# A change to a kernel

A Trainium2 kernel in raw Bass. Each change is traced through the code before it is run; then its result is given, and at the end why.

## The inputs

From the reference program:

~~~python
D_MODEL = 1024
BATCH = 1
SEQ = 512
DEPTH = 1
DEC_BATCH = 8
DEC_SEQ = 8
PAST_LEN = 2048
PAGE_SIZE = 128
N_HEADS = 8
HEAD_DIM = 128
HD_ATT = N_HEADS * HEAD_DIM
ATT_SCALE = HEAD_DIM ** -0.5
N_IDX_HEADS = 8
IDX_DIM = 64
IDX_SCALE = IDX_DIM ** -0.5 * N_IDX_HEADS ** -0.5
TOPK_MAX = 256
Q_BLOCK = 32
N_BUCKETS = 32
MAX_DISTANCE = 128
CHUNK = 128
SG_GROUPS = 8
SG_GROUP_DIM = 128
D_SG = SG_GROUPS * SG_GROUP_DIM
D_FF = 2816
CONV_W = 3
EPS = 1e-6
IN_SPLIT_SIZES = (HD_ATT, HD_ATT, HD_ATT, N_IDX_HEADS * IDX_DIM, N_IDX_HEADS, IDX_DIM, D_SG, D_SG, D_MODEL, D_MODEL)
W_IN_COLS = sum(IN_SPLIT_SIZES)
kernel_name = 'hybrid_dsa_gmlp_convffn_step'
_drawn_inputs = setup_inputs
def setup_inputs(seed: int = 0) -> dict:
    key = jax.random.key(seed)
    ks = jax.random.split(key, 24)
    f32 = jnp.float32
    n_pages = PAST_LEN // PAGE_SIZE
    n_used = DEC_BATCH * n_pages
    n_phys = n_used + n_used // 4
    def nrm(k, shape, scale=1.0):
        return jax.random.normal(k, shape, f32) * scale
    page_table = jax.random.permutation(ks[6], n_phys)[:n_used].reshape(DEC_BATCH, n_pages).astype(jnp.int32)
    return {
        'x_prompt': nrm(ks[0], (BATCH, SEQ, D_MODEL)),
        'x_sample': nrm(ks[1], (DEC_BATCH, DEC_SEQ, D_MODEL)),
        'cache_k': nrm(ks[2], (DEPTH, n_phys, PAGE_SIZE, N_HEADS, HEAD_DIM)),
        'cache_v': nrm(ks[3], (DEPTH, n_phys, PAGE_SIZE, N_HEADS, HEAD_DIM)),
        'cache_idx_k': nrm(ks[4], (DEPTH, n_phys, PAGE_SIZE, IDX_DIM)),
        'state_ffn_conv': nrm(ks[5], (DEPTH, DEC_BATCH, CONV_W - 1, 2 * D_FF)),
        'page_table': page_table,
        'rel_bias': nrm(ks[7], (N_BUCKETS, N_HEADS), 0.5),
        'norm_mix_g': 1.0 + nrm(ks[8], (DEPTH, D_MODEL), 0.05),
        'w_in': nrm(ks[9], (DEPTH, D_MODEL, W_IN_COLS), D_MODEL ** -0.5),
        'sg_norm_g': 1.0 + nrm(ks[10], (DEPTH, D_SG), 0.05),
        'sg_w_s': nrm(ks[11], (DEPTH, SG_GROUPS, CHUNK, CHUNK), CHUNK ** -0.5),
        'sg_b': 1.0 + nrm(ks[12], (DEPTH, SG_GROUPS, CHUNK), 0.05),
        'w_branch_a': nrm(ks[13], (DEPTH, HD_ATT, D_MODEL), HD_ATT ** -0.5),
        'w_branch_b': nrm(ks[14], (DEPTH, D_SG, D_MODEL), D_SG ** -0.5),
        'w_out': nrm(ks[15], (DEPTH, D_MODEL, D_MODEL), D_MODEL ** -0.5),
        'norm_ffn_g': 1.0 + nrm(ks[16], (DEPTH, D_MODEL), 0.05),
        'w_up': nrm(ks[17], (DEPTH, D_MODEL, 2 * D_FF), D_MODEL ** -0.5),
        'ffn_conv_w': nrm(ks[18], (DEPTH, CONV_W, 2 * D_FF), CONV_W ** -0.5),
        'ffn_conv_b': nrm(ks[19], (DEPTH, 2 * D_FF), 0.01),
        'w_down': nrm(ks[20], (DEPTH, D_FF, D_MODEL), D_FF ** -0.5),
        'norm_final_g': 1.0 + nrm(ks[21], (D_MODEL,), 0.05),
    }
def setup_inputs(seed=0):
    import zlib
    import numpy as np
    out = dict(_drawn_inputs(seed))
    spreads = {}
    factors = {'sg_b': 3.138, 'ffn_conv_b': 8.0}
    for name, (base, spread) in spreads.items():
        noise = np.random.default_rng([zlib.crc32(name.encode()), seed]).standard_normal(out[name].shape)
        drawn = base * np.exp(spread * noise) if base else spread * noise
        out[name] = jnp.asarray(drawn.astype(out[name].dtype))
    for name, factor in factors.items():
        out[name] = (out[name] * factor).astype(out[name].dtype)
    return out
~~~

## The kernel

This version passes the check below. Parts that the changes do not touch are left out, as marked.

~~~python
import math
from contextlib import ExitStack
import numpy as np
import concourse.bass as bass
from concourse import mybir
F32 = mybir.dt.float32
F32R = mybir.dt.float32r
I32 = mybir.dt.int32
ALU = mybir.AluOpType
ACT = mybir.ActivationFunctionType
AX_X = mybir.AxisListType.X
P = 128
D = 1024
KT = D // P
TP = 512
NB_, NS = 8, 8
# ... lines 17 to 19 left out
R = 5
H, HD = 8, 128
IDX = 64
PAGE, NPAGES = 128, 16
# ... lines 24 to 31 left out
EPS = 1e-6
# ... lines 33 to 37 left out
BIASW = 384
# ... lines 39 to 89 left out
def hybrid_kernel(nc, x_prompt, x_sample, cache_k, cache_v, cache_idx_k, state_ffn_conv, page_table, rel_bias,
# ... lines 91 to 103 left out
        def add(self, *name):
            self.slots[name] = (self.fills, self.fills % self.banks, self.fills // self.banks)
            self.fills += 1
    class Pairs:
        def __init__(self):
            self.uses, self.at, self.slots = [0, 0], 0, {}
        def add(self, *name, at=None):
            at = self.at if at is None else at
            self.slots[name] = (at, self.uses[at])
# ... lines 113 to 118 stand in the diff
            + [('gb', c) for c in range(4, 8)] + [('su', c) for c in range(6)] + rows(2, 3)
            + [('su', c) for c in range(6, 8)])
    side_at, todo = {}, list(side)
    def steps(tile):
        return KT if tile[0] == 'sv' else 2 * KT
# ... lines 124 to 135 left out
    for place in places:
        n = quota(place)
        whole = place[:3] if place[0] == 'K' else place
        side_at.setdefault(whole, [])
        part_at[place] = []
        while n and todo:
            m = min(n, steps(todo[0]) - step)
            part_at[place].append((todo[0], step, step + m))
            n, step = n - m, step + m
            if step == steps(todo[0]):
# ... lines 146 to 161 stand in the diff
    for r in range(1, 4):
        for h in range(H):
            single.add('ps', r, h)
# ... lines 165 to 267 left out
    with ctx:
        def at(name, off, words, dt=F32, rows=P):
            return nc.alloc_sbuf_tensor_at(name, [rows, words], dt, offset=ARENA + 4 * off)
        def blocks(a, n):
            return a.rearrange("p (n c) -> p n c", n=n)
        BLK = KT * T
# ... lines 274 to 288 left out
        ST = at("ST", o_st, 120)
        VT = at("VT", o_vt, 200)
        ones = at("ones", o_ones, P)
        PTAB = at("PTAB", o_ptab, NB_ * NPAGES, I32, 1)
# ... lines 293 to 298 left out
        R2 = at("R2", o_r2, 4608)
# ... lines 300 to 317 left out
        xn1 = Act("xn1", o_xh, o_xl)
        xn2 = Act("xn2", o_xl, o_x)
# ... lines 320 to 324 left out
        xT0 = blocks(at("xT0", o_x, BLK)[:, :], KT)
        xT1 = blocks(at("xT1", o_xh, BLK)[:, :], KT)
        xT2 = blocks(at("xT2", o_xl, BLK)[:, :], KT)
        SQ = [blocks(at(f"SQ{i}", o, BLK)[:, :], KT) for i, o in enumerate((o_xh, o_r1, o_x))]
# ... lines 329 to 347 left out
        def const(name, rows=P):
            o, w = COFF[name]
            return CST[0:rows, o:o + w]
        ident = const('ident')
        XL = blocks(R1[:, 0:5120], 5)
        BV = blocks(R1[:, 5120:8192], H)
        RBB = blocks(R1[0:32, 8192:9216], H)
        VR = blocks(R1[:, 9216:9472], 2)
# ... lines 356 to 361 stand in the diff
        IQSW = blocks(R3[:, 1792:2048], 4)
        IKN = [R3[:, 2048 + 512 * i:2560 + 512 * i].rearrange("p (j a d) -> p j a d", j=4, a=2) for i in range(4)]
        IKT = [R3[:, 4096 + 512 * i:4608 + 512 * i] for i in range(2)]
# ... lines 365 to 367 left out
        IKNEW = blocks(ST[:, 0:32], 4)
        RLN = ST[:, 32:64]
        TMP32 = blocks(ST[:, 64:96], 4)
# ... lines 371 to 413 left out
        YO = blocks(R1[:, 0:1024 * R], R)
        MX = [ST[:, 24 + 16 * i:28 + 16 * i] for i in range(2)]
        NM = [ST[:, 28 + 16 * i:32 + 16 * i] for i in range(2)]
# ... lines 417 to 422 stand in the diff
        def S_(name):
            if name not in sems:
                sems[name] = ctx.enter_context(nc.semaphore(name))
            return sems[name]
# ... lines 427 to 435 left out
        def bank(*n):
            return PS[:, 4 + single.slots[n][1], :]
        def pbank(*n):
            return PS[:, 2 * pair.slots[n][0]:2 * pair.slots[n][0] + 2, :]
# ... lines 440 to 443 left out
        def filled(e, *n):
            if n in single.slots:
                e.wait_ge(single_filled, single.slots[n][0] + 1)
            else:
                at, use = pair.slots[n]
                e.wait_ge(pair_filled[at], use + 1)
        def drained(e, *n):
            if n in single.slots:
                e.wait_ge(single_drained[single.slots[n][1]], single.slots[n][2] + 1)
            else:
                at, use = pair.slots[n]
                e.wait_ge(pair_drained[at], use + 1)
        def claim(e, *n):
            if n in single.slots:
                _, k, use = single.slots[n]
                if use:
                    e.wait_ge(single_drained[k], use)
            else:
                k, use = pair.slots[n]
                if use:
                    e.wait_ge(pair_drained[k], use)
        def drains(*n):
            return single_drained[single.slots[n][1]] if n in single.slots else pair_drained[pair.slots[n][0]]
        def width(r):
            return P if r < 4 else TS
# ... lines 469 to 492 left out
        def chunk_words(name):
            return {'ikw': 72 * KT, 'dn': 11 * P}.get(name[0], 256 * KT)
# ... lines 495 to 501 stand in the diff
            n, c = chunks[name][0], chunk_words(name)
            e.wait_ge(S_("high_ready"), n + 1)
            e.tensor_tensor(WL[n % NW][:, 0:c], W[n % NW][:, 0:c], WH[n % NH][:, 0:c].bitcast(F32),
                            ALU.subtract).then_inc(low_count[name][0], 1)
        def down_splits(c):
            return (4 + c,) if c < 2 else (2 * c + 2, 2 * c + 3) if c < 7 else ()
        def split_after(split):
            first, seen = {}, set()
            for n, (name, tile) in enumerate(chunk_list):
# ... lines 511 to 522 left out
            def after(*tile):
                for n in first.get(tile, ()):
                    if n + 1 < len(chunk_list):
                        split(*chunk_list[n + 1][0])
# ... lines 527 to 540 left out
        def load_keys(e, G, n):
            key_freed(e, G, n)
            kp, a = n // 2, n % 2
            e.indirect_dma_start(out=KH[(n + 2) % 4], out_offset=None,
                                 in_=cache_k[0].rearrange("n (k r) h d -> (n k) (r h d)", r=2),
                                 in_offset=bass.IndirectOffsetOnAxis(ap=KROW[:, 16 * G + kp:16 * G + kp + 1], axis=0),
                                 element_offset=2 * D * a).then_inc(key_in[n % 4], 16)
        @block.sync
        def _(sp):
            w_in_v = w_in[0].rearrange("(k p) n -> p k n", p=P)
            def load_chunk(name):
                n = chunks[name][0]
                slot = n % NW
                if n >= NW:
                    chunk_used(sp, n - NW)
                kind, i = name[0], (name[1] if len(name) > 1 else 0)
                dst = blocks(W[slot][:, :], KT)
                if kind in ('iq', 'q', 'k', 'v', 'sv', 'su', 'gb', 'ga'):
                    c = COL[kind] + 256 * i
                    sp.dma_start(dst, w_in_v[:, :, c:c + 256]).then_inc(weights_in[slot], 16)
                elif kind == 'ikw':
                    d = W[slot][:, 0:576].rearrange("p (k c) -> p k c", k=KT)
                    sp.dma_start(d[:, :, 0:64], w_in_v[:, :, COL['ik']:COL['ik'] + 64]).then_inc(weights_in[slot], 16)
                    sp.dma_start(d[:, :, 64:72], w_in_v[:, :, COL['iw']:COL['iw'] + 8]).then_inc(weights_in[slot], 16)
                elif kind in ('wb', 'wa', 'out'):
                    m = {'wb': w_branch_b, 'wa': w_branch_a, 'out': w_out}[kind]
                    sp.dma_start(dst, m[0].rearrange("(k p) n -> p k n", p=P)[:, :, 256 * i:256 * i + 256])\
                        .then_inc(weights_in[slot], 16)
                elif kind == 'up':
                    u = w_up[0].rearrange("(k p) n -> p k n", p=P)
                    for a in range(2):
                        sp.dma_start(dst[:, :, 128 * a:128 * a + 128], u[:, :, FF * a + P * i:FF * a + P * i + P])\
                            .then_inc(weights_in[slot], 16)
                else:
                    c, kh = name[1:]
                    u = w_down[0].rearrange("(k p) n -> p k n", p=P)
                    sp.dma_start(blocks(W[slot][:, 0:1408], 11), u[:, 11 * kh:11 * kh + 11, P * c:P * c + P])\
                        .then_inc(weights_in[slot], 16)
            sp.dma_start(CST[:, 0:NKEPT], consts[:, 0:NKEPT]).then_inc(S_("ident_in"), 16)
# ... lines 580 to 595 stand in the diff
                             bass.AP(page_table.tensor, NPAGES * bb, [[0, 32], [4 * NPAGES, 2], [1, NPAGES]]))\
                    .then_inc(S_("rows_in"), 16)
            sp.wait_ge(S_("table_in"), 16)
            for s in range(16):
                if s >= 4:
                    for name in {4: [('q', 0), ('q', 1), ('q', 2)], 8: [('q', 3)], 12: [('k', 0)]}.get(s, ()):
                        load_chunk(name)
                    filled(sp, 't', s - 4)
                idx_pages(sp, s, 0)
                if s == 7:
# ... lines 606 to 608 left out
                    sp.dma_start(x_scr[0], xT0).then_inc(S_("x_out"), 16)
# ... lines 610 to 684 left out
            for r in range(R):
# ... lines 686 to 688 left out
                sp.dma_start(dst, YO[0:width(r), r, :]).then_inc(S_("y_stored"), 16)
            sp.wait_ge(S_("stored_sp"), 48)
            sp.wait_ge(S_("y_stored"), 16 * R)
        @block.gpsimd
        def _(pool):
            steps = [0]
            def link(ins):
                steps[0] += 1
                ins.then_inc(S_("pool_step"), 1)
                pool.wait_ge(S_("pool_step"), steps[0])
            link(pool.memset(IKPAD[64:128, 0, :], 0.0))
            link(pool.memset(IKPAD[0:64, 1, :], 0.0))
            link(pool.memset(IQB[:, :, :], 0.0))
            pool.memset(ones[:, :], 1.0).then_inc(S_("ones_set"), 1)
            pool.wait_ge(S_("ones_set"), 1)
# ... lines 704 to 709 stand in the diff
                idx_pages(pool, s, 1)
            pool.wait_ge(S_("rows_in"), 64)
            pool.wait_ge(S_("consts_in"), 16)
            link(pool.tensor_copy(RB[:, 32:64], PROW[:, :]))
            link(pool.tensor_scalar(RB[:, 32:64], RB[:, 32:64], 64.0, const('lane')[:, 0:1], ALU.mult, ALU.add))
            link(pool.tensor_copy(KROW[:, :], RB[:, 32:64]))
            drained(pool, 'bias', H - 1)
            link(pool.memset(Vn[64:128, :], 0.0))
            pool.dma_start(bias_scr, BV).then_inc(S_("bias_out"), 16)
            pool.wait_ge(S_("bias_out"), 16)
            pool.dma_start(BT, bass.AP(bias_scr.tensor, 127, [[H * BIASW - 1, P], [BIASW, H], [1, 256]]))\
                .then_inc(S_("bt_in"), 16)
            for g in range(2):
                for j in range(4):
                    for b in range(4):
                        pool.dma_start(NBr[32 * j + 8 * b:32 * j + 8 * b + 8, g, :],
                                       bass.AP(bias_scr.tensor, 127 + (4 * g + j) * BIASW,
                                               [[H * BIASW - 1, 8], [1, 136]])).then_inc(S_("nbr_in"), 16)
            drained(pool, 'ikw')
# ... lines 729 to 736 left out
            pool.memset(ST[:, 110:111], 0.0).then_inc(S_("iqb_ready"), 1)
# ... lines 738 to 748 left out
            for r in range(R):
# ... lines 750 to 753 left out
                pool.dma_start(dst, KO[r % 2][0:width(r), :]).then_inc(S_(f"k_stored{r % 2}"), 16)
# ... lines 755 to 790 left out
            pool.memset(ST[0:1, 110:111], 0.0).then_inc(S_("new_keys_ready"), 1)
# ... lines 792 to 813 left out
            for g in range(8):
                drained(pool, 'sgs', g)
                pool.tensor_tensor(obT[:, g, :], obT[:, g, :], TMPS[g % 2], ALU.mult).then_inc(S_("ob_whole"), 1)
            for c in range(8):
                drained(pool, 'wb', c)
                pool.tensor_tensor(mT[:, c, :], mT[:, c, :], TMPS[c % 2], ALU.add)\
# ... lines 820 to 826 stand in the diff
            squares_sum(1)
            filled(pool, 'rms', 1, 1)
            pool.wait_ge(S_("stored_pool"), 48)
# ... lines 830 to 854 left out
        def _(pe):
            def done(ins, *n):
                ins.then_inc(single_filled if n in single.slots else pair_filled[pair.slots[n][0]], 1)
            def split(name, width, nk=KT):
                n = chunks[name][0]
                pe.wait_ge(*low_count[name])
                return (blocks(WH[n % NH][:, 0:nk * width], nk), blocks(WL[n % NW][:, 0:nk * width], nk))
            def products(out, wts, cols, x, k, n, tokens, first, last):
                hi, lo = wts
# ... lines 864 to 873 stand in the diff
                        last = products(ptile(*name)[0:m, a, :], wts, cols, x, k, k,
                                        slice(HALF * a, HALF * a + HALF), k == 0, k == KT - 1)
                done(last, *name)
# ... lines 877 to 888 stand in the diff
                    last = pe.matmul(bank('rms', i, a)[:, 0:HALF], ones[:, :], SQ[i][:, k, HALF * a:HALF * a + HALF],
                                     start=(k == 0), stop=(k == KT - 1))
                    if k == KT - 1:
                        done(last, 'rms', i, a)
            def row_tile(kind, c, r, first=0, last=KT):
                hi, lo = split((kind, c), 256)
                if first == 0:
                    claim(pe, kind, c, r)
                out, t = pbank(kind, c, r)[0:width(r), 0, 0:256], slice(P * r, P * r + width(r))
# ... lines 898 to 903 left out
            def column_tile(kind, c, first=0, last=2 * KT):
                wts = split((kind, c // 2), 256)
                if first == 0:
                    claim(pe, kind, c)
                for n in range(first, last):
                    a, k = n // KT, n % KT
                    end = products(ptile(kind, c)[:, a, :], wts, column(c), xn1, k, k,
                                   slice(HALF * a, HALF * a + HALF), k == 0, k == KT - 1)
                if last == 2 * KT:
                    done(end, kind, c)
# ... lines 914 to 922 stand in the diff
                    for i in range(4):
# ... lines 924 to 945 stand in the diff
            for m in range(4):
                last = pe.matmul(bank('iqsw')[:, 64 * m:64 * m + 64], const('swap'), iqT[:, m, TP:T],
                                 start=True, stop=True)
            done(last, 'iqsw')
            drained(pe, 'ikw')
            for i, (a, b) in enumerate(((0, TP), (TP, T))):
                claim(pe, f'ikd{i}')
                done(pe.matmul(bank(f'ikd{i}')[:, 0:b - a], const('dup', 72), IKW[0:72, a:b], start=True, stop=True),
# ... lines 954 to 1145 left out
            for c in range(8):
                project3(('out', c), split(('out', c // 2), 256), column(c), mg,
                         (lambda k: pe.wait_ge(S_("mg_split"), k + 1)) if c == 0 else None)
                if c == 0:
                    pe.wait_ge(S_("state_in"), 32)
                    for q in range(2):
                        claim(pe, 'state', q)
                        for i in range(4 if q == 0 else 2):
                            n = 64 if (q, i) == (1, 1) else P
                            last = pe.transpose(bank('state', q)[:, P * i:P * i + n], SRAW[0:n, 4 * q + i, :],
                                                ident[0:n, 0:n])
                        done(last, 'state', q)
            rms_sum(1, 0)
            rms_sum(1, 7)
            for f in range(FB):
# ... lines 1161 to 1167 stand in the diff
                    claim(pe, 'dn', c)
                for a in range(2):
                    out, t = ptile('dn', c)[:, a, :], slice(HALF * a, HALF * a + HALF)
                    for k in range(11):
# ... lines 1172 to 1174 left out
                        pe.matmul(out, hi[:, k, :], gated(n, 0)[:, t], start=(n == 0), stop=False)
# ... lines 1176 to 1181 left out
            for c, kh in DOWN:
                down(c, kh)
                if (c, kh) == (1, 1):
                    pe.wait_ge(S_("conv_rows"), FB)
                    for q in range(2):
                        claim(pe, 'ho', q)
                        for i in range(4 if q == 0 else 3):
                            n = 4 * q + i
                            src = HCP if n == 0 else HCS[:, P * (n - 1):min(P * n, 704)]
                            m = src.shape[-1]
                            last = pe.transpose(bank('ho', q)[0:m, P * i:P * i + P], src, ident)
                        done(last, 'ho', q)
# ... lines 1194 to 1200 stand in the diff
                        last = pe.transpose(bank('y', r, q)[0:width(r), P * i:P * i + P],
                                            YN[:, 4 * q + i, P * r:P * r + width(r)], ident)
                    done(last, 'y', r, q)
        @block.scalar
        def _(act):
            def split_high(*name):
                n, value = chunks[name]
                act.wait_ge(weights_in[n % NW], value)
                if n >= NH:
                    chunk_used(act, n - NH)
                c = chunk_words(name)
                act.activation(WH[n % NH][:, 0:c], W[n % NW][:, 0:c], ACT.Copy).then_inc(S_("high_ready"), 1)
            def square(i, kind, c):
                if kind:
                    drained(act, kind, c)
                act.activation(SQ[i][:, c, :], xT[i][:, c, :], ACT.Square).then_inc(S_("squares_act"), 1)
            def root(i):
                drained(act, 'rms', i, 0)
                drained(act, 'rms', i, 1)
                act.activation(RS[i], RS[i], ACT.Sqrt).then_inc(S_("rms_root"), 1)
            def high(x, k, ready, value, signal):
                act.wait_ge(S_(ready), value)
                act.activation(x.hi_block(k), x.whole_block(k), ACT.Copy).then_inc(S_(signal), 1)
            after = split_after(split_high)
            def side_tile(*tile):
# ... lines 1226 to 1237 left out
                act.activation(dst, src, {'sv': ACT.Copy, 'su': ACT.Gelu_apprx_tanh}.get(kind, ACT.Sigmoid))\
# ... lines 1239 to 1242 left out
                for tile in side_at.get(place, ()):
                    side_tile(*tile)
            def query(c):
# ... lines 1246 to 1269 stand in the diff
            k = 0
            for r in range(1, 4):
                for h in range(H):
# ... lines 1273 to 1278 left out
            for s in range(18):
                if s < 16:
# ... lines 1281 to 1283 left out
                    act.activation(IKT[s % 2], bank('t', s), ACT.Copy).then_inc(drains('t', s), 1)
# ... lines 1285 to 1297 left out
            act.wait_ge(S_("bias_out"), 16)
            for c in range(8):
                after('k', c)
                filled(act, 'k', c)
                act.activation(halves(kT[:, c, :]), ptile('k', c), ACT.Copy).then_inc(drains('k', c), 1)
            for r in range(R):
                for q in range(2):
# ... lines 1305 to 1307 left out
                    act.activation(KO[r % 2][0:width(r), 512 * q:512 * q + 512], bank('kt', r, q)[0:width(r)],
                                   ACT.Copy).then_inc(drains('kt', r, q), 1)
            def prompt_exp(h):
                act.wait_ge(S_("max_ready"), h + 1)
                for r in range(4):
                    n, o = P * (r + 1), SP_OFF[r]
                    last = act.activation(L[h % 2][:, o:o + n], L[h % 2][:, o:o + n], ACT.Exp,
                                          bias=NM[h % 2][:, r:r + 1], accum_out=SU[h % 2][:, r:r + 1])
                last.then_inc(S_("exp_done"), 1)
            for c in range(4):
# ... lines 1318 to 1325 left out
                for r in range(R):
# ... lines 1327 to 1330 left out
                    act.activation(dst, pbank('v', c, r)[0:width(r), 0, 0:256], ACT.Copy).then_inc(drains('v', c, r), 1)
            for h in range(H + 1):
                if h:
# ... lines 1334 to 1336 left out
                    act.activation(oaT[:, h - 1, 0:TP], bank('pv', h - 1), ACT.Copy).then_inc(drains('pv', h - 1), 1)
                if h < H:
# ... lines 1339 to 1341 left out
                    for r in range(4):
                        filled(act, 'pt', h, r)
                        act.activation(PT[:, 0:r + 1, P * r:P * r + P], blocks(bank('pt', h, r), 4)[:, 0:r + 1, :],
                                       ACT.Copy).then_inc(drains('pt', h, r), 1)
# ... lines 1346 to 1363 left out
            for G in range(2):
# ... lines 1365 to 1367 left out
                for g in range(2):
                    act.activation(LS[:, g, :], LS[:, g, :], ACT.Exp, bias=NM[0][:, g:g + 1],
                                   accum_out=SU[0][:, g:g + 1]).then_inc(S_("sample_exp"), 1)
# ... lines 1371 to 1387 left out
            for g in range(8):
                act.activation(oa.hi_block(g), oa.whole_block(g), ACT.Copy).then_inc(S_("oa_high"), 1)
# ... lines 1390 to 1398 left out
            act.activation(SS, SS, ACT.Sqrt).then_inc(S_("sv_root"), 1)
            after('wa', 6)
            filled(act, 'wa', 7)
            for g in range(8):
                high(ob, g, "ob_whole", g + 1, "ob_high")
            for c in range(8):
                after('wb', c)
                high(mg, c, "merged", c + 1, "mg_high")
            for c in range(8):
                after('out', c)
# ... lines 1409 to 1415 stand in the diff
            for f in range(FB):
                for k in range(2):
                    after('up', f, k)
# ... lines 1419 to 1422 left out
                    hp, pt = HPb[f % 2][k], pbank('up', f, k)
# ... lines 1424 to 1433 left out
                    act.activation(CB[f % 2][k], hp[:, 2:594], ACT.Identity, bias=VT[:, 156 + fb:157 + fb],
                                   scale=VT[:, 112 + fb:113 + fb]).then_inc(S_("tap2_done"), 1)
# ... lines 1436 to 1451 left out
        def _(dve):
            steps = [0]
            def link(ins):
                steps[0] += 1
                ins.then_inc(S_("dve_step"), 1)
                dve.wait_ge(S_("dve_step"), steps[0])
            def low(x, k, ready, value, signal):
                dve.wait_ge(S_(ready), value)
# ... lines 1460 to 1475 stand in the diff
                    dve.scalar_tensor_tensor(dst[:, k, :], xT[i][:, k, :], VT[:, gcol + k:gcol + k + 1], RS[i],
                                             ALU.mult, ALU.mult).then_inc(S_("xn_whole"), 1)
# ... lines 1478 to 1500 stand in the diff
            filled(dve, 'iqsw')
            dve.tensor_copy(IQSW, blocks(bank('iqsw')[:, 0:256], 4)).then_inc(drains('iqsw'), 1)
# ... lines 1503 to 1517 left out
            dve.tensor_tensor(TMP32, blocks(bank('iwrep')[:, 0:32], 4),
                              const('hmask')[:, None, :].broadcast_to([P, 4, 8]), ALU.mult).then_inc(drains('iwrep'), 1)
# ... lines 1520 to 1533 left out
            for r in range(1, 4):
                n, o = P * (r + 1), SP_OFF[r]
                for h in range(H):
# ... lines 1537 to 1540 left out
                    else:
                        dve.wait_ge(S_("relu_used"), k)
                        dve.scalar_tensor_tensor(MS[:, o:o + n], RL[k % 2][:, 0:n], IWS[:, r, h:h + 1],
                                                 MS[:, o:o + n], ALU.mult, ALU.add).then_inc(S_("relu_used"), 1)
# ... lines 1545 to 1550 left out
            for kc in range(4):
                filled(dve, 'ss', kc)
                rows, o = slice(TS * (kc // 2), TS * (kc // 2) + TS), 512 * (kc % 2)
                dve.tensor_copy(S[rows, o:o + 512], pbank('ss', kc)[rows, 0, :]).then_inc(drains('ss', kc), 1)
# ... lines 1555 to 1572 left out
            def sample_mask():
# ... lines 1574 to 1589 left out
                dve.tensor_tensor(MASK[TS:P, 1024:1024 + TS].rearrange("p (b t) -> p b t", b=8),
                                  const('newblock')[TS:P, :].rearrange("p (b t) -> p b t", b=8),
                                  M8[:, None, :].broadcast_to([TS, 8, 8]), ALU.add).then_inc(S_("sample_mask"), 1)
            def prompt_max(h):
                for r in range(4):
# ... lines 1595 to 1597 left out
                    dve.tensor_tensor_reduce(out=L[h % 2][:, o:o + n], in0=bank('pl', h, r)[:, 0:n], in1=MB[:, o:o + n],
                                             scale=1.0, scalar=MARK, op0=ALU.add, op1=ALU.max,
                                             accum_out=MX[h % 2][:, r:r + 1]).then_inc(drains('pl', h, r), 1)
                drained(dve, 'pl', h, 3)
                dve.tensor_scalar(NM[h % 2], MX[h % 2], -1.0, None, ALU.mult).then_inc(S_("max_ready"), 1)
# ... lines 1603 to 1619 left out
            for G in range(2):
# ... lines 1621 to 1671 left out
                dve.tensor_scalar(NM[0][:, 0:2], MX[0][:, 0:2], -1.0, None, ALU.mult).then_inc(S_("sample_max"), 1)
# ... lines 1673 to 1694 left out
            for c in range(8):
# ... lines 1696 to 1705 left out
                if c == 5:
                    dve.tensor_scalar(SS, SS, 1.0 / D, EPS, ALU.mult, ALU.add).then_inc(S_("sv_mean"), 1)
# ... lines 1708 to 1720 left out
            dve.tensor_tensor(BD.rearrange("p g (b t) -> p g b t", b=8),
# ... lines 1722 to 1724 left out
                              .broadcast_to([TS, 8, 8, 8]), ALU.mult).then_inc(drains('bd'), 1)
            drained(dve, 'bd')
            dve.memset(ST[0:1, 111:112], 0.0).then_inc(S_("bd_ready"), 1)
            for g in range(8):
# ... lines 1729 to 1731 left out
                dve.tensor_tensor(blocks(TMPS[g % 2][:, 0:TP], 4), blocks(bank('sg', g), 4),
                                  SB[:, g, None, :].broadcast_to([P, 4, P]), ALU.add).then_inc(drains('sg', g), 1)
                filled(dve, 'sgs', g)
                dve.tensor_tensor(blocks(TMPS[g % 2][:, TP:T], 8), blocks(bank('sgs', g)[:, 0:TS], 8),
                                  SB[:, g, None, 0:8].broadcast_to([P, 8, 8]), ALU.add).then_inc(drains('sgs', g), 1)
# ... lines 1737 to 1771 left out
            for f in range(FB):
# ... lines 1773 to 1786 left out
                dve.tensor_tensor(blocks(a[:, TP:T], 8), window(cg), window(cv), ALU.mult).then_inc(S_("act_whole"), 1)
# ... lines 1788 to 1840 left out
~~~

## The check

Each version is built for the chip and then run in the instruction-level simulator with its race detector on. The run must end, and the outputs must be finite and agree with the reference within bounds. A version can fail by a data race, a semaphore race, a deadlock, NaN or inf, wrong values, a read of memory that it has not written, or a refusal by the build. The simulator fills memory that was never written with NaN and refuses most reads of bytes that still belong to an earlier tile.

## Change 1, to the kernel above

~~~diff
--- before.py
+++ after.py
@@ -113,6 +113,7 @@
             self.uses[at] += 1
             self.at = 1 - at
     single, pair = Singles(4), Pairs()
+    RAW_AT = ((), (0, 1), (2, 3), (4,))
     def rows(*cs):
         return [('sv', c, r) for c in cs for r in range(R)]
     side = ([('ga', c) for c in range(8)] + [('gb', c) for c in range(4)] + rows(0, 1)
@@ -146,16 +147,19 @@
                 side_at[whole].append(todo.pop(0))
                 step = 0
     assert not todo
+    single.add('vec')
     for r in range(R):
-        for q in range(2):
-            single.add('x', r, q)
-    single.add('vec')
-    for a in range(2):
-        single.add('rms', 0, a)
-    for h in range(H):
+        pair.add('xs', r)
+    for h in range(4):
         single.add('bias', h)
     for m in range(4):
         pair.add('iq', m)
+        if m == 0:
+            for h in range(4, H):
+                single.add('bias', h)
+        for r in RAW_AT[m]:
+            single.add('x', r, 0)
+            single.add('x', r, 1)
     pair.add('ikw')
     for n in ('iqsw', 'ikd0', 'ikd1', 'ikwT', 'iwrep'):
         single.add(n)
@@ -356,6 +360,8 @@
         RBT = R1[0:32, 9472:9480]
         iqT = blocks(R2[:, 0:2304], 4)
         IKW = R2[:, 2304:2880]
+        SQX = R2[:, 0:1024]
+        DG = [R2[:, 1024 + P * i:1024 + P * i + P] for i in range(2)]
         IKPAD = blocks(R2[:, 2880:3904], 2)
         MS = R3[:, 0:SP_COLS]
         IQB = blocks(R3[:, 1280:1792], 4)
@@ -417,6 +423,7 @@
         SU = [ST[:, 32 + 16 * i:36 + 16 * i] for i in range(2)]
         RC = [ST[:, 36 + 16 * i:40 + 16 * i] for i in range(2)]
         SS = ST[:, 60:65]
+        SX = ST[:, 112:117]
         PEAKS = blocks(ST[:, 112:118], 2)
         PS = ctx.enter_context(nc.psum_tensor("PS", [P, 8, 512], F32))
         sems = {}
@@ -495,7 +502,7 @@
         POOL_SPLITS = ('k', 'v')
         low_count, counts = {}, [0, 0]
         for name, _ in chunk_list:
-            on_pool = name[0] in POOL_SPLITS
+            on_pool = name[0] in POOL_SPLITS or name == ('iq', 0)
             counts[on_pool] += 1
             low_count[name] = (S_("low_ready_pool" if on_pool else "low_ready"), counts[on_pool])
         def split_low(e, *name):
@@ -580,16 +587,9 @@
             for r in range(R):
                 src = x_prompt[0, P * r:P * r + P, :] if r < 4 else x_sample.rearrange("b s d -> (b s) d")
                 sp.dma_start(XL[0:width(r), r, :], src).then_inc(S_(f"x_in{r}"), 16)
+            load_chunk(('iq', 0))
             sp.dma_start(CST[:, NKEPT:NCONST], consts[:, NKEPT:NCONST]).then_inc(S_("consts_in"), 16)
-            for i, g in enumerate((norm_mix_g[0], norm_ffn_g[0], norm_final_g)):
-                sp.dma_start(VR[8 * i:8 * i + 8, 0, :], g.rearrange("(k c) -> k c", k=8)).then_inc(S_("vec_in"), 16)
-            cw = ffn_conv_w[0].rearrange("j (f c) -> (j f) c", c=P)
-            sp.dma_start(VR[24:128, 0, :], cw[0:104, :]).then_inc(S_("vec_in"), 16)
-            sp.dma_start(VR[0:28, 1, :], cw[104:132, :]).then_inc(S_("vec_in"), 16)
-            sp.dma_start(VR[28:72, 1, :], ffn_conv_b[0].rearrange("(f c) -> f c", c=P)).then_inc(S_("vec_in"), 16)
-            sp.dma_start(RBT, rel_bias).then_inc(S_("rb_in"), 16)
-            sp.dma_start(PTAB[:, :], page_table.rearrange("(o b) n -> o (b n)", o=1)).then_inc(S_("table_in"), 16)
-            for name in (('iq', 0), ('iq', 1), ('ikw',)):
+            for name in (('iq', 1), ('ikw',)):
                 load_chunk(name)
             for bb in range(4):
                 sp.dma_start(PROW[32 * bb:32 * bb + 32, :].rearrange("p (g k) -> p g k", g=2),
@@ -704,6 +704,7 @@
             pool.wait_ge(S_("rb_in"), 16)
             pool.tensor_copy(RBB, RBT[:, :, None].broadcast_to([32, H, P])).then_inc(S_("rbb_set"), 1)
             pool.wait_ge(S_("rbb_set"), 1)
+            split_low(pool, 'iq', 0)
             pool.wait_ge(S_("x_in4"), 16)
             pool.wait_ge(S_("table_in"), 16)
             for s in range(4):
@@ -820,7 +821,7 @@
                     .then_inc(S_("merged"), 1)
             def squares_sum(i):
                 for k in range(1, 7):
-                    pool.wait_ge(S_("squares_act"), (0, 4, 12)[i] + k + 1)
+                    pool.wait_ge(S_("squares_act"), (0, 0, 8)[i] + k + 1)
                     pool.tensor_tensor(SQ[i][:, 0, :], SQ[i][:, 0, :], SQ[i][:, k, :], ALU.add)\
                         .then_inc(S_("squares_summed"), 1)
                     pool.wait_ge(S_("squares_summed"), 6 * i - 6 + k)
@@ -864,10 +865,12 @@
                 pe.matmul(out, hi[:, k, cols], x.hi_block(n)[:, tokens], start=first, stop=False)
                 pe.matmul(out, hi[:, k, cols], x.lo_block(n)[:, tokens], start=False, stop=False)
                 return pe.matmul(out, lo[:, k, cols], x.hi_block(n)[:, tokens], start=False, stop=last)
-            def project3(name, wts, cols, x, ready=None):
+            def project3(name, wts, cols, x, ready=None, between=None):
                 claim(pe, *name)
                 m = cols.stop - cols.start
                 for a in range(2):
+                    if between and a == 1:
+                        between()
                     for k in range(KT):
                         if ready and a == 0:
                             ready(k)
@@ -877,12 +880,10 @@
             def column(c):
                 return slice(P * (c % 2), P * (c % 2) + P)
             def rms_sum(i, k):
-                if i and k == 0:
+                if k == 0:
                     pe.wait_ge(S_("squares_summed"), 6 * i)
-                elif i or k < 4:
-                    pe.wait_ge(S_("squares_act"), (0, 4, 12)[i] + k + 1)
                 else:
-                    pe.wait_ge(S_("squares_dve"), k - 3)
+                    pe.wait_ge(S_("squares_act"), (0, 0, 8)[i] + k + 1)
                 for a in range(2):
                     if k == 0:
                         claim(pe, 'rms', i, a)
@@ -914,9 +915,7 @@
             def side_parts(*place):
                 for tile, first, last in part_at[place]:
                     (row_tile if tile[0] == 'sv' else column_tile)(*tile, first, last)
-            pe.wait_ge(S_("ident_in"), 16)
-            for r in range(R):
-                pe.wait_ge(S_(f"x_in{r}"), 16)
+            def turned_rows(r):
                 for q in range(2):
                     claim(pe, 'x', r, q)
                     w = width(r)
@@ -924,22 +923,36 @@
                         last = pe.transpose(bank('x', r, q)[:, P * i:P * i + w],
                                             XL[0:w, r, P * (4 * q + i):P * (4 * q + i) + P], ident[0:w, 0:w])
                     done(last, 'x', r, q)
+            def bias_rows(hs):
+                for h in hs:
+                    claim(pe, 'bias', h)
+                    done(pe.matmul(bank('bias', h)[:, 0:BIASW], RBB[:, h, :], const('bucket', 32), start=True, stop=True),
+                         'bias', h)
+            pe.wait_ge(S_("ident_in"), 16)
             pe.wait_ge(S_("vec_in"), 96)
             claim(pe, 'vec')
             pe.transpose(bank('vec')[:, 0:128], VR[:, 0, :], ident)
             done(pe.transpose(bank('vec')[:, 128:200], VR[0:72, 1, :], ident[0:72, 0:72]), 'vec')
-            pe.wait_ge(S_("ones_set"), 1)
-            for k in range(KT):
-                rms_sum(0, k)
+            for r in range(R):
+                w = width(r)
+                pe.wait_ge(S_("row_scale"), r + 1)
+                claim(pe, 'xs', r)
+                for k in range(KT):
+                    last = pe.matmul(pbank('xs', r)[:, k // 4, P * (k % 4):P * (k % 4) + w],
+                                     XL[0:w, r, P * k:P * k + P], DG[r % 2][0:w, 0:w], start=True, stop=True)
+                done(last, 'xs', r)
             pe.wait_ge(S_("rbb_set"), 1)
             pe.wait_ge(S_("consts_in"), 16)
-            for h in range(H):
-                claim(pe, 'bias', h)
-                done(pe.matmul(bank('bias', h)[:, 0:BIASW], RBB[:, h, :], const('bucket', 32), start=True, stop=True),
-                     'bias', h)
+            bias_rows(range(4))
             for m in range(4):
-                project3(('iq', m), split(('iq', m // 2), 256), column(m), xn1,
-                         (lambda k: pe.wait_ge(S_("xn_ready"), k + 1)) if m == 0 else None)
+                if m == 0:
+                    project3(('iq', m), split(('iq', m // 2), 256), column(m), xn1,
+                             lambda k: pe.wait_ge(S_("row_ready"), 3), lambda: pe.wait_ge(S_("row_ready"), R))
+                    bias_rows(range(4, H))
+                else:
+                    project3(('iq', m), split(('iq', m // 2), 256), column(m), xn1)
+                for r in RAW_AT[m]:
+                    turned_rows(r)
             project3(('ikw',), split(('ikw',), 72), slice(0, 72), xn1)
             drained(pe, 'iq', 3)
             claim(pe, 'iqsw')
@@ -1161,7 +1174,7 @@
                 wts = split(('up', f), 256)
                 for k2 in range(2):
                     project3(('up', f, k2), wts, column(k2), xn2,
-                             (lambda k: pe.wait_ge(S_("xn_ready"), 8 + k + 1)) if (f, k2) == (0, 0) else None)
+                             (lambda k: pe.wait_ge(S_("xn_ready"), k + 1)) if (f, k2) == (0, 0) else None)
             def down(c, kh):
                 hi, lo = split(('dn', c, kh), P, 11)
                 if kh == 0:
@@ -1194,7 +1207,7 @@
             rms_sum(2, 0)
             rms_sum(2, 7)
             for q in range(2):
-                pe.wait_ge(S_("xn_whole"), 20 + 4 * q)
+                pe.wait_ge(S_("xn_whole"), 12 + 4 * q)
                 for r in range(R):
                     claim(pe, 'y', r, q)
                     for i in range(4):
@@ -1246,24 +1259,48 @@
                 after('q', c)
                 filled(act, 'q', c)
                 act.activation(halves(qT[:, c, :]), ptile('q', c), ACT.Copy, scale=ATT_SCALE).then_inc(drains('q', c), 1)
+            for i, g in enumerate((norm_mix_g[0], norm_ffn_g[0], norm_final_g)):
+                act.dma_start(VR[8 * i:8 * i + 8, 0, :], g.rearrange("(k c) -> k c", k=8)).then_inc(S_("vec_in"), 16)
+            cw = ffn_conv_w[0].rearrange("j (f c) -> (j f) c", c=P)
+            act.dma_start(VR[24:128, 0, :], cw[0:104, :]).then_inc(S_("vec_in"), 16)
+            act.dma_start(VR[0:28, 1, :], cw[104:132, :]).then_inc(S_("vec_in"), 16)
+            act.dma_start(VR[28:72, 1, :], ffn_conv_b[0].rearrange("(f c) -> f c", c=P)).then_inc(S_("vec_in"), 16)
+            act.dma_start(RBT, rel_bias).then_inc(S_("rb_in"), 16)
+            act.dma_start(PTAB[:, :], page_table.rearrange("(o b) n -> o (b n)", o=1)).then_inc(S_("table_in"), 16)
+            act.wait_ge(S_("ones_set"), 1)
+            act.activation(ST[:, 118:119], ones[:, 0:1], ACT.Sqrt)
+            def row_sum(r):
+                w = width(r)
+                act.wait_ge(S_(f"x_in{r}"), 16)
+                act.activation(SQX[0:w], XL[0:w, r, :], ACT.Square, accum_out=SX[0:w, r:r + 1]).then_inc(S_("row_sum"), 1)
+                act.wait_ge(S_("row_mean"), r + 1)
+                act.activation(SX[0:w, r:r + 1], SX[0:w, r:r + 1], ACT.Sqrt).then_inc(S_("row_root"), 1)
+            def row_high(r):
+                t = slice(P * r, P * r + width(r))
+                drained(act, 'xs', r)
+                act.activation(xn1.hi[:, :, t], xn1.whole[:, :, t], ACT.Copy).then_inc(S_("row_high"), 1)
+            def bias_out(hs):
+                for h in hs:
+                    filled(act, 'bias', h)
+                    act.activation(BV[:, h, :], bank('bias', h)[:, 0:BIASW], ACT.Copy).then_inc(drains('bias', h), 1)
             for r in range(R):
-                filled(act, 'x', r, 0)
-                act.activation(xT0[:, 0:4, P * r:P * r + width(r)], blocks(bank('x', r, 0), 4)[:, :, 0:width(r)],
-                               ACT.Copy).then_inc(drains('x', r, 0), 1)
-            drained(act, 'x', R - 1, 0)
-            for k in range(4):
-                square(0, None, k)
-            split_high('iq', 0)
-            root(0)
-            for h in range(H):
-                filled(act, 'bias', h)
-                act.activation(BV[:, h, :], bank('bias', h)[:, 0:BIASW], ACT.Copy).then_inc(drains('bias', h), 1)
-            for k in range(KT):
-                high(xn1, k, "xn_whole", k + 1, "xn_high")
+                row_sum(r)
+                if r:
+                    row_high(r - 1)
+                if r == 3:
+                    split_high('iq', 0)
+            row_high(R - 1)
+            bias_out(range(4))
             for m in range(4):
                 after('iq', m)
                 filled(act, 'iq', m)
                 act.activation(halves(iqT[:, m, :]), ptile('iq', m), ACT.Copy).then_inc(drains('iq', m), 1)
+                if m == 0:
+                    bias_out(range(4, H))
+                for r in RAW_AT[m]:
+                    filled(act, 'x', r, 0)
+                    act.activation(xT0[:, 0:4, P * r:P * r + width(r)], blocks(bank('x', r, 0), 4)[:, :, 0:width(r)],
+                                   ACT.Copy).then_inc(drains('x', r, 0), 1)
             after('ikw')
             filled(act, 'ikw')
             act.activation(halves(IKW[0:72, :]), ptile('ikw')[0:72], ACT.Copy).then_inc(drains('ikw'), 1)
@@ -1409,7 +1446,7 @@
                 square(1, 'out', c)
             root(1)
             for k in range(KT):
-                high(xn2, k, "xn_whole", 8 + k + 1, "xn_high")
+                high(xn2, k, "xn_whole", k + 1, "xn_high")
             def gated_high(f):
                 act.wait_ge(S_("act_whole"), f + 1)
                 act.activation(gated(f, 0), gated_whole(f), ACT.Copy).then_inc(S_("act_high"), 1)
@@ -1460,16 +1497,12 @@
                 dve.tensor_tensor(x.lo_block(k), x.whole_block(k), x.hi_block(k).bitcast(F32), ALU.subtract)\
                     .then_inc(S_(signal), 1)
             after = split_after(lambda *name: split_low(dve, *name) if name[0] not in POOL_SPLITS else None)
-            def squares_low():
-                for k in range(4, 8):
-                    dve.tensor_tensor(SQ[0][:, k, :], xT0[:, k, :], xT0[:, k, :], ALU.mult)\
-                        .then_inc(S_("squares_dve"), 1)
             def normalise(i, gcol):
                 for a in range(2):
                     filled(dve, 'rms', i, a)
                     dve.tensor_scalar(halves(RS[i])[:, a, :], bank('rms', i, a)[:, 0:HALF], 1.0 / D, EPS,
                                       ALU.mult, ALU.add).then_inc(drains('rms', i, a), 1)
-                dve.wait_ge(S_("rms_root"), i + 1)
+                dve.wait_ge(S_("rms_root"), i)
                 link(dve.reciprocal(RS[i], RS[i]))
                 def whole(k):
                     dst = YN if i == 2 else (xn1, xn2)[i].whole
@@ -1478,23 +1511,53 @@
                 for k in range(KT):
                     whole(k)
                     if i < 2 and k:
-                        low((xn1, xn2)[i], k - 1, "xn_high", 8 * i + k, "xn_ready")
+                        low((xn1, xn2)[i], k - 1, "xn_high", 8 * (i - 1) + k, "xn_ready")
                 if i < 2:
-                    low((xn1, xn2)[i], KT - 1, "xn_high", 8 * i + KT, "xn_ready")
-            for r in range(R):
-                filled(dve, 'x', r, 1)
-                dve.tensor_copy(xT0[:, 4:8, P * r:P * r + width(r)], blocks(bank('x', r, 1), 4)[:, :, 0:width(r)])\
-                    .then_inc(drains('x', r, 1), 1)
-            drained(dve, 'x', R - 1, 1)
-            squares_low()
+                    low((xn1, xn2)[i], KT - 1, "xn_high", 8 * (i - 1) + KT, "xn_ready")
+            def row_scale(r):
+                w = width(r)
+                dve.wait_ge(S_("row_sum"), r + 1)
+                dve.tensor_scalar(SX[0:w, r:r + 1], SX[0:w, r:r + 1], 1.0 / D, EPS, ALU.mult, ALU.add)\
+                    .then_inc(S_("row_mean"), 1)
+                dve.wait_ge(S_("row_root"), r + 1)
+                link(dve.reciprocal(SX[0:w, r:r + 1], SX[0:w, r:r + 1]))
+                if r >= 2:
+                    filled(dve, 'xs', r - 2)
+                dve.tensor_scalar(DG[r % 2][0:w, 0:w], ident[0:w, 0:w], SX[0:w, r:r + 1], None, ALU.mult)\
+                    .then_inc(S_("row_scale"), 1)
+            def row_whole(r):
+                w = width(r)
+                filled(dve, 'xs', r)
+                dve.tensor_tensor(xn1.whole[:, :, P * r:P * r + w],
+                                  pbank('xs', r).rearrange("p a (b c) -> p (a b) c", c=P)[:, :, 0:w],
+                                  VT[:, 0:KT, None].broadcast_to([P, KT, w]), ALU.mult)\
+                    .then_inc(drains('xs', r), 1)
+            def row_low(r):
+                t = slice(P * r, P * r + width(r))
+                dve.wait_ge(S_("row_high"), r + 1)
+                dve.tensor_tensor(xn1.lo[:, :, t], xn1.whole[:, :, t], xn1.hi[:, :, t].bitcast(F32), ALU.subtract)\
+                    .then_inc(S_("row_ready"), 1)
+            dve.wait_ge(S_("ident_in"), 16)
             filled(dve, 'vec')
             dve.tensor_copy(VT[:, :], bank('vec')[:, 0:200]).then_inc(drains('vec'), 1)
             drained(dve, 'vec')
-            drained(dve, 'x', R - 1, 0)
-            split_low(dve, 'iq', 0)
-            normalise(0, 0)
-            for t in (('iq', 0), ('iq', 2)):
-                after(*t)
+            for r in range(R):
+                row_scale(r)
+                if r:
+                    row_whole(r - 1)
+                if r > 1:
+                    row_low(r - 2)
+            row_whole(R - 1)
+            row_low(R - 2)
+            row_low(R - 1)
+            after('iq', 0)
+            for m in (1, 2, 3):
+                if m == 2:
+                    after('iq', 2)
+                for r in RAW_AT[m]:
+                    filled(dve, 'x', r, 1)
+                    dve.tensor_copy(xT0[:, 4:8, P * r:P * r + width(r)], blocks(bank('x', r, 1), 4)[:, :, 0:width(r)])\
+                        .then_inc(drains('x', r, 1), 1)
             dve.wait_ge(S_("ident_in"), 16)
             dve.wait_ge(S_("consts_in"), 16)
             dve.tensor_copy(MS[:, 0:P], const('caus'))
~~~

### Trace

**1. Hunks in order.**
- `RAW_AT` is added.
- Singles become vec, bias0-3, bias4-7, then x by `RAW_AT`. `rms 0` is gone and pairs gain `xs` 0..4.
- `SQX` = R2[0:1024], `DG` = R2[1024:1280], `SX` = ST[112:117].
- `('iq',0)` counts in `low_ready_pool`, and the pool runs its split.
- SP loads iq0 sooner. The vector, `rel_bias` and page-table DMAs move to the ACT queue.
- `squares_act`, `rms_root`, `xn_whole`, `xn_high` and `xn_ready` thresholds drop.
- `project3` gains `between`.
- PE: vec, five xs tiles, bias 0-3, iq0, bias 4-7, then iq1..3 with the raw transposes.
- ACT and DVE: row sum, mean, root, scale, whole, high, low; x evacuations move into the iq loop.

**2. Single fills.** `single_filled` is one counter, so PE order must equal `add` order. By number: vec 0, bias0-3 = 1..4, bias4-7 = 5..8, x(0,0)=9, x(0,1)=10, x(1,·)=11,12, x(2,·)=13,14, x(3,·)=15,16, x(4,·)=17,18, iqsw 19. PE issues exactly this, since `RAW_AT[0]` is empty and m=1 calls `turned_rows(0)`, `(1)`. Bank 4+0 is used by vec, bias3, bias7, x(1,1), x(3,1). ACT and DVE both increment that drain semaphore, but each fill follows `claim` on the previous drain, so the increments are serialized.

**3. Pairs.** xs0 is on pair 0 use 0, xs1 on 1/0, xs2 on 0/1, xs3 on 1/1, xs4 on 0/2; iq0 on 1/2, iq1 on 0/3, iq2 on 1/3, iq3 on 0/4, ikw on 1/4. PE keeps this order. xs4 needs `pair_drained[0] >= 2`, from `row_whole(0)` and `(2)`. DVE reaches `row_whole(2)` after `row_scale(3)`, which needs nothing of xs4.

**4. Does the row pipeline lock?**
- ACT runs sum0, sum1, high0, sum2, high1, sum3, high2, split iq0, sum4, high3, high4.
- DVE runs scale0, scale1, whole0, scale2, whole1, low0, scale3, whole2, low1, scale4, whole3, low2, whole4, low3, low4.
- First trip: `row_sum` 1, `row_mean` 1, `row_root` 1, `row_scale` 1, then xs0.
- `row_sum(1)` needs `row_mean` 2, given by scale1 straight after scale0. high0 needs whole0, which follows scale1.
- Middle: scale3 needs `row_sum` 4, which follows high1, which needs whole1, already issued before it.
- Last: scale4 needs sum4, after high2 and the iq0 split; high2 needs whole2, earlier on DVE. The split needs the iq0 load, which SP issues after the x loads.

No cycle appears.

**5. DG and SX hazards.** scale2 overwrites `DG[0]` after `filled(dve, 'xs', 0)`. The mean is written in place by DVE and signalled, ACT's root waits `row_mean`, and the reciprocal waits `row_root`. The reciprocal goes through `link`, so the next op's pointer scalar is not stale. The Trainium skill's VectorE page warns of that same-engine read, and the wait removes it.

**6. SQX against iqT.** iqT[0] is words 0:576, iqT[1] 576:1152, iqT[2] 1152:1728, so both SQX and DG are overlaid. Square r reaches Square r+1 through `row_sum`, DVE and `row_mean`. The iqT writes follow `filled iq m`, after all xs matmuls on the in-order PE. IKPAD starts at 2880, beyond the scratch.

**7. xs matmul.** `XL[0:w, r, 128 cols]` stationary against diagonal [w,w] gives [128,w] in a PSUM bank, at most 512 fp32. Eight results sit at distinct columns with start=True. The PSUM page says start clears bits and not data, and no group is left open, so earlier columns survive. The view `p (a b) c` merges a stride of 512 with four of 128. For r=4 only 0:64 are read, and only 64 rows of XL are touched. Multiplying by `VT[:, 0:8]`, the mix gain, after `drained(dve, 'vec')` gives x·rs·g.

**8. iq0 readiness.** First half is tokens 0:288 with `row_ready >= 3`, covering 0:384; `between` waits 5 before 288:576. `row_low` increments only after `row_high`, so high and low are both complete. Rows 3 and 4 are written outside the first half's tokens.

**9. Weight split.** Pool waits `high_ready` 1; ACT gives it after row_high(2), and ACT needs the pool only for `ones_set`. PE waits `low_ready_pool` 1. The k and v counts are recomputed by the same loop. DVE still splits iq1 at `after('iq',0)` and ikw at m=2; ACT's high for ikw comes at m=2 too, after its m=1 drains. PE's ikw follows. No cycle.

**10. Moved DMAs.** Six on `vec_in` give 96; `rb_in` and `table_in` each get 16. ACT issues them before any wait. `ones` is awaited before the table-warming Sqrt, and word 118 lies outside SX.

**11. Later thresholds.** Squares: i=1 waits 1..8, i=2 waits 9..16, with the four early ACT squares gone. `rms_root` becomes 1 and 2. `xn_whole` runs to 8 for xn2, then 12 and 16 for YN. `xn_high` and `xn_ready` run 1..8. `squares_summed` stays 6 and 12. All agree with the removed counts.

**12. Longer life of XL.** XL = R1[0:5120] is now read until after iq3, whereas it used to be finished before bias. Pool still goes from `drained(pool, 'bias', H - 1)` to `memset(Vn[64:128, :])` and to the BT and NBr loads, possible after iq0. Does any of them lie in R1[0:5120]? BV starts at 5120 and RBB at 8192, clear. The placements of Vn, BT and NBr are left out, so this cannot be closed. VR is consumed first, so an overlay there would be safe. k writes come after ikw on PE, hence after the transposes.

**13. xT0 written later.** SP's store at s==7 has its preceding lines left out. ACT's x(4,0) copy precedes its ikw drain, which PE awaits before the page transposes. DVE's x(4,1) precedes its iqsw drain. The s==7 store follows `filled t 3`, so late xT0 is probably ordered.

**14. Weighing.** No printed line gives a fault. The riskiest new access is the late `XL` read in `turned_rows` against pool writes released by bias 7, resting on unseen placements. For the new scratch, `filled(dve, 'xs', r - 2)` closes the reuse. The forecast is a pass, with a data race as the main alternative.

Verdict before the run: it passes the check (chance of passing: 69 in 100).

### Result

The version passed the check. It also gave the right result on a Trainium2 chip.

## Why change 1 passed

A near version deadlocked:

~~~text
DeadlockException: Deadlock detected!
simulate(): machine quiescent with 18 timeline(s) still parked — deadlock:
  core 0 I-13907: parked on SemWait { wait: SyncWait { sync_type: semaphore, id: 193, ant_name: Some("squares_summed"), wait_mode: sem_ge_imm, wait_value: Some(6), wait_reg: None }, receive_overhead_ns: 12 }
  core 0 I-18252: parked on SemWait { wait: SyncWait { sync_type: semaphore, id: 105, ant_name: Some("single_drained2"), wait_mode: sem_ge_imm, wait_value: Some(66), wait_reg: None }, receive_overhead_ns: 4 }
[cut]
~~~

From that version to this one:

~~~diff
--- before.py
+++ after.py
@@ -822,5 +822,5 @@
             def squares_sum(i):
                 for k in range(1, 7):
-                    pool.wait_ge(S_("squares_act"), (0, 4, 12)[i] + k + 1)
+                    pool.wait_ge(S_("squares_act"), (0, 0, 8)[i] + k + 1)
                     pool.tensor_tensor(SQ[i][:, 0, :], SQ[i][:, 0, :], SQ[i][:, k, :], ALU.add)\
                         .then_inc(S_("squares_summed"), 1)
@@ -881,10 +881,8 @@
                 return slice(P * (c % 2), P * (c % 2) + P)
             def rms_sum(i, k):
-                if i and k == 0:
+                if k == 0:
                     pe.wait_ge(S_("squares_summed"), 6 * i)
-                elif i or k < 4:
-                    pe.wait_ge(S_("squares_act"), (0, 4, 12)[i] + k + 1)
                 else:
-                    pe.wait_ge(S_("squares_dve"), k - 3)
+                    pe.wait_ge(S_("squares_act"), (0, 0, 8)[i] + k + 1)
                 for a in range(2):
                     if k == 0:
@@ -950,5 +948,5 @@
                 if m == 0:
                     project3(('iq', m), split(('iq', m // 2), 256), column(m), xn1,
-                             lambda k: pe.wait_ge(S_("xn_ready"), 3), lambda: pe.wait_ge(S_("xn_ready"), R))
+                             lambda k: pe.wait_ge(S_("row_ready"), 3), lambda: pe.wait_ge(S_("row_ready"), R))
                     bias_rows(range(4, H))
                 else:
@@ -1177,5 +1175,5 @@
                 for k2 in range(2):
                     project3(('up', f, k2), wts, column(k2), xn2,
-                             (lambda k: pe.wait_ge(S_("xn_ready"), 8 + k + 1)) if (f, k2) == (0, 0) else None)
+                             (lambda k: pe.wait_ge(S_("xn_ready"), k + 1)) if (f, k2) == (0, 0) else None)
             def down(c, kh):
                 hi, lo = split(('dn', c, kh), P, 11)
@@ -1210,5 +1208,5 @@
             rms_sum(2, 7)
             for q in range(2):
-                pe.wait_ge(S_("xn_whole"), 20 + 4 * q)
+                pe.wait_ge(S_("xn_whole"), 12 + 4 * q)
                 for r in range(R):
                     claim(pe, 'y', r, q)
@@ -1281,5 +1279,5 @@
                 t = slice(P * r, P * r + width(r))
                 drained(act, 'xs', r)
-                act.activation(xn1.hi[:, :, t], xn1.whole[:, :, t], ACT.Copy).then_inc(S_("xn_high"), 1)
+                act.activation(xn1.hi[:, :, t], xn1.whole[:, :, t], ACT.Copy).then_inc(S_("row_high"), 1)
             def bias_out(hs):
                 for h in hs:
@@ -1449,5 +1447,5 @@
             root(1)
             for k in range(KT):
-                high(xn2, k, "xn_whole", 8 + k + 1, "xn_high")
+                high(xn2, k, "xn_whole", k + 1, "xn_high")
             def gated_high(f):
                 act.wait_ge(S_("act_whole"), f + 1)
@@ -1505,5 +1503,5 @@
                     dve.tensor_scalar(halves(RS[i])[:, a, :], bank('rms', i, a)[:, 0:HALF], 1.0 / D, EPS,
                                       ALU.mult, ALU.add).then_inc(drains('rms', i, a), 1)
-                dve.wait_ge(S_("rms_root"), i + 1)
+                dve.wait_ge(S_("rms_root"), i)
                 link(dve.reciprocal(RS[i], RS[i]))
                 def whole(k):
@@ -1514,7 +1512,7 @@
                     whole(k)
                     if i < 2 and k:
-                        low((xn1, xn2)[i], k - 1, "xn_high", 8 * i + k, "xn_ready")
+                        low((xn1, xn2)[i], k - 1, "xn_high", 8 * (i - 1) + k, "xn_ready")
                 if i < 2:
-                    low((xn1, xn2)[i], KT - 1, "xn_high", 8 * i + KT, "xn_ready")
+                    low((xn1, xn2)[i], KT - 1, "xn_high", 8 * (i - 1) + KT, "xn_ready")
             def row_scale(r):
                 w = width(r)
@@ -1537,7 +1535,7 @@
             def row_low(r):
                 t = slice(P * r, P * r + width(r))
-                dve.wait_ge(S_("xn_high"), r + 1)
+                dve.wait_ge(S_("row_high"), r + 1)
                 dve.tensor_tensor(xn1.lo[:, :, t], xn1.whole[:, :, t], xn1.hi[:, :, t].bitcast(F32), ALU.subtract)\
-                    .then_inc(S_("xn_ready"), 1)
+                    .then_inc(S_("row_ready"), 1)
             dve.wait_ge(S_("ident_in"), 16)
             filled(dve, 'vec')
~~~

The change removes the first normalisation's increments: four ACT squares, `root(0)`, and eight each of `xn_whole`, `xn_high` and `xn_ready`. Every later absolute threshold must drop with them.

The easiest break is `squares_sum(1)`. Before it, `square(1, 'out', c)` now supplies only 8 `squares_act` increments. With `(0, 0, 8)[i] + k + 1` the pool waits for 2..7 and PE's `rms_sum(1, 7)` for 8.

The near version kept `(0, 4, 12)`. Its pool waits were 6..11, so at k = 4 it needed 9 and stopped with `squares_summed` at 3. That matches the message parked on `squares_summed`, value 6, likely PE's `rms_sum(1, 0)`. The parked `single_drained2` at 66 is likely downstream.

Other stale thresholds lay behind it: `rms_sum(1, 7)` at 12, `rms_root` at `i + 1` = 2 after one root, `xn_whole` from 9 with 8 due, and 20 for YN with 16 ever given. `xn_high` and `xn_ready`, fed 5 row increments plus 8, were asked for up to 16. Fixing only the first was not run. The passing version lowers these and gives rows their own `row_high` and `row_ready`.

The rule, that a wait needs enough increments that do not depend on it, comes from the code and the deadlock message.

The trace in hindsight. Step 11 decided it, by matching later thresholds to the removed increments. One statement there is false: "i=1 waits 1..8, i=2 waits 9..16". The code waits for 2..7 in the pool and 8 on PE, then 10..15 and 16; 1 and 9 are never awaited. The conclusion stands.

Step 9 leaned on left-out lines of `split_after`. Step 12 left open where `Vn`, BT and NBr lie against XL, and step 13 guessed at the store near `s == 7`. The pass with the race detector found no conflict in either for the simulator, and the chip run gave the right result. Step 14 named XL as the riskiest place, while the near version broke at the counts of step 11.

To carry over. When a change deletes one stage's increments to semaphores shared with later stages, recount every later absolute threshold on every engine against the increments that remain, and give replacement stages with a different count their own semaphores.
